# A change to a kernel

A Trainium2 kernel in Tile. Each change is traced through the code before it is run; then its result is given, and at the end why.

## The inputs

From the reference program:

~~~python
D_MODEL = 1024
BATCH = 1
SEQ = 256
DEPTH = 2
GRID_W = 64
CTX_LEN = 256
Q_BLOCK = 128
ROPE_THETA = 10000.0
EPS = 1e-6
N_MOD = 6
MLA_HEADS = 8
MLA_NOPE = 64
MLA_ROPE = 32
MLA_V = 64
MLA_Q_RANK = 384
MLA_KV_RANK = 256
POOL_WINDOWS = (2, 4, 8, 16)
POOL_WIDTH = 512
POOL_GROUP = POOL_WIDTH // len(POOL_WINDOWS)
MIX0_IN = MLA_Q_RANK + MLA_KV_RANK + MLA_ROPE + POOL_WIDTH
MIX0_OUT = MLA_HEADS * MLA_V + POOL_WIDTH
GQA_HEADS = 8
GQA_KV_HEADS = 2
GQA_HEAD_DIM = 128
GQA_GROUP = GQA_HEADS // GQA_KV_HEADS
GQA_Q_W = GQA_HEADS * GQA_HEAD_DIM
GQA_KV_W = GQA_KV_HEADS * GQA_HEAD_DIM
D_FF = 2816
CONV_W = 3
N_EVEN = (DEPTH + 1) // 2
N_ODD = DEPTH // 2
DEPTH_2 = 1
DA_HEADS = 8
DA_HEAD_DIM = 64
DA_V_DIM = 2 * DA_HEAD_DIM
DA_QK_W = DA_HEADS * 2 * DA_HEAD_DIM
DA_V_W = DA_HEADS * DA_V_DIM
DIL_PAIRS = ((128, 1), (512, 4), (2048, 16))
DIL_HEADS_PER_GROUP = 4
DIL_HEADS = DIL_HEADS_PER_GROUP * len(DIL_PAIRS)
DIL_HEAD_DIM = 64
DIL_W = DIL_HEADS * DIL_HEAD_DIM
def setup_inputs(seed=0):
    out = dict(first_inputs(seed))
    for name, value in second_inputs(seed + 1).items():
        if name != "x":
            out[name + "_2"] = value
    return out
def setup_inputs(seed=0):
    import zlib
    import numpy as np
    out = dict(_drawn_inputs(seed))
    spreads = {}
    factors = {'mla_g_q': 8.0,
     'mla_g_kv': 2.669,
     'gqa_g_q': 8.0,
     'gqa_g_k': 8.0,
     'ffn_conv_b': 3.477,
     'lambda_q1_2': 29.016,
     'lambda_k1_2': 56.424,
     'lambda_q2_2': 200.0,
     'lambda_k2_2': 3.51,
     'g_post_ffn2_2': 3.256}
    for name, (base, spread) in spreads.items():
        noise = np.random.default_rng([zlib.crc32(name.encode()), seed]).standard_normal(out[name].shape)
        drawn = base * np.exp(spread * noise) if base else spread * noise
        out[name] = __import__('jax').numpy.asarray(drawn.astype(out[name].dtype))
    for name, factor in factors.items():
        out[name] = (out[name] * factor).astype(out[name].dtype)
    return out
~~~

## The kernel

This version passes the check below. Parts that the changes do not touch are left out, as marked.

~~~python
import math
from contextlib import ExitStack
import numpy as np
import concourse.bass as bass
import concourse.tile as tile
from concourse import mybir
F32 = mybir.dt.float32
F32R = mybir.dt.float32r
I32 = mybir.dt.int32
AF = mybir.ActivationFunctionType
ALU = mybir.AluOpType
AX = mybir.AxisListType
PSUM = bass.MemoryType.PSUM
P = 128
D = 1024
T = 256
KD = D // P
FF = 2816
KF = FF // P
HF = KF // 2
EPS = 1e-6
NEG = -1e30
LAMBDA_INIT = 0.8 - 0.6 * math.exp(-0.3 * 0)
EXP_MAX = 87.0
VECS = [
    ("conv_w", 2 * 3 * KF),
    ("conv_b", 2 * KF),
    ("g_q", 3),
    ("g_kv", 2),
    ("pool_s", 4),
# ... lines 31 to 40 left out
VOFF = {}
# ... lines 42 to 45 left out
NVEC = _o
CONSTS = [("cos_a", 64), ("sin_a", 64), ("cos_c", 256), ("sin_c", 256), ("inv", 8), ("edge", 32),
          ("gq", 128), ("gk", 128)]
COFF = {}
# ... lines 50 to 53 left out
NCONST = _o
MOD_GROUPS = []
# ... lines 56 to 59 left out
TWO_PI_PARTS_BIG = (6.25, 0.033203125, -1.7821788787841797e-05)
TWO_PI_PARTS_BIG += (2 * math.pi - sum(TWO_PI_PARTS_BIG),)
class Root:
    def __init__(self, name, shape, dtype, cls):
        self.name, self.shape, self.dtype, self.cls = name, tuple(shape), dtype, cls
        n = int(np.prod(shape[1:]))
        self.ix = np.arange(n, dtype=np.int32).reshape(shape[1:])
        self.writes, self.reads, self.lastpe = [], [], None
        self.first, self.last, self.left = None, None, 0
        self.tile, self.slot = None, None
# ... lines 70 to 82 left out
class View:
    def __init__(self, root, chain=(), parts=(0, P), ix=None):
        self.root, self.chain, self.parts = root, chain, parts
        self.ix = root.ix if ix is None else ix
    def _next(self, step, parts=None, ix=None):
        return View(self.root, self.chain + (step,), parts or self.parts, self.ix if ix is None else ix)
    def __getitem__(self, key):
        key = key if isinstance(key, tuple) else (key,)
        a, b, _ = key[0].indices(self.parts[1] - self.parts[0])
        p0 = self.parts[0]
        return self._next(("get", key), (p0 + a, p0 + b), self.ix[key[1:]])
# ... lines 94 to 106 left out
    def to_broadcast(self, shape):
        return self._next(("broadcast", shape), ix=np.broadcast_to(self.ix, shape[1:]))
    def bitcast(self, dtype):
        return self._next(("bitcast", dtype))
    def ap(self):
        a = self.root.tile
        for step in self.chain:
            if step[0] == "get":
                a = a[step[1]]
            elif step[0] == "rearrange":
                a = a.rearrange(step[1], **step[2])
            elif step[0] == "broadcast":
                a = a.to_broadcast(step[1])
            else:
                a = a.bitcast(step[1])
        return a
# ... lines 123 to 126 left out
    def __init__(self, program, name):
        self.program, self.name = program, name
    def __getattr__(self, method):
        return lambda *a, **k: self.program.record(self.name, method, a, k)
class Program:
    ENGINES = ("tensor", "scalar", "vector", "gpsimd", "sync")
    LATENCY = {"tensor": 200.0, "scalar": 150.0, "vector": 150.0, "gpsimd": 80.0, "sync": 100.0}
    TO_TENSOR = 110.0
    TICK, WARM = 3410.0, 3060
    DMA_LATENCY = 2000.0
    DMA_RATE = 330.0
    def __init__(self):
        self.ops, self.shift = [], 0
        for e in self.ENGINES:
            setattr(self, e, Engine(self, e))
    def tile(self, shape, dtype, cls, name):
        return View(Root(name, shape, dtype, cls))
    @staticmethod
    def region(v):
        return (v.parts[0], v.parts[1], int(v.ix.min()), int(v.ix.max()))
    @staticmethod
    def overlap(a, b):
        return a[0] < b[1] and b[0] < a[1] and a[2] <= b[3] and b[2] <= a[3]
# ... lines 150 to 228 left out
    def nbytes(self, op):
        v = op.kw["out"] if isinstance(op.kw["out"], View) else op.kw["in_"]
        return (v.parts[1] - v.parts[0]) * v.ix.size * 4
    def schedule(self, capacity):
        import heapq
        ops = self.ops
        N = len(ops)
# ... lines 236 to 241 left out
        live = {c: np.zeros(N + 1, np.int32) for c in capacity}
# ... lines 243 to 255 left out
        front = 0
# ... lines 257 to 260 left out
        while len(order) < N:
# ... lines 262 to 313 left out
            done[i] = True
            moved = False
            while done[front]:
                front += 1
                moved = True
            for u in op.users:
                u.n -= 1
                lat = self.LATENCY[e] + (self.TO_TENSOR if u.engine == "tensor" else 0.0)
                u.ready = max(u.ready, op.end + (lat if u.engine != e or e == "sync" else 0.0))
                if u.n == 0:
                    heapq.heappush(pending[u.engine], (u.ready, u.prio, u.index))
            for r in op.roots:
                r.left -= 1
                if r.left == 0 and r.cls in capacity:
                    free[r.cls].append((op.end + self.LATENCY[e], r.slot))
                    moved = True
            if moved:
                for c, b in blocked.items():
                    for _ in range(min(6, len(b))):
                        p, j = heapq.heappop(b)
                        heapq.heappush(pending[ops[j].engine], (t, p, j))
        order.sort(key=lambda o: (o.start, o.index))
        self.order = order
        return max(o.end for o in order)
    def trace(self, nc, make):
        res = lambda a: a.ap() if isinstance(a, View) else a
        for op in self.order:
            for r in op.roots:
                if r.tile is None:
                    r.tile = make(r)
            getattr(getattr(nc, op.engine), op.method)(*[res(a) for a in op.args],
                                                       **{k: res(v) for k, v in op.kw.items()})
class Net:
    SLOTS = {"act": 32, "raw": 4, "tmp": 7, "row": 6, "small": 24, "psum": 8}
    def __init__(self, ctx, tc, ap, probe=None):
        self.ctx, self.tc, self.ap, self.probe = ctx, tc, ap, probe
        self.nc = Program()
        self.n = 0
    def trace(self):
        tc = self.tc
        model = self.nc.schedule(self.SLOTS)
        pools = {c: self.ctx.enter_context(tc.tile_pool(name=c, bufs=1, **({"space": PSUM} if c == "psum" else {})))
                 for c in ["const", *self.SLOTS]}
        size = {"act": 1024, "raw": 2048, "tmp": 512, "small": 16, "row": 256, "psum": 512}
        def make(r):
            if r.cls == "const":
                return pools["const"].tile(list(r.shape), r.dtype, name=r.name)
            assert int(np.prod(r.shape[1:])) == size[r.cls], r.name
            return pools[r.cls].tile(list(r.shape), r.dtype, tag=f"{r.cls}{r.slot}", name=r.name)
# ... lines 363 to 365 left out
    def nm(self, s):
        self.n += 1
        return f"{s}_{self.n}"
    def const(self, shape, name, dtype=F32):
        return self.nc.tile(shape, dtype, "const", name)
    def act(self, s="act"):
        return self.nc.tile([P, 2, 512], F32R, "act", self.nm(s))
    def actf(self, s="actf"):
        return self.nc.tile([P, 1024], F32, "act", self.nm(s))
    def tmp(self, n=512, s="tmp"):
        return self.nc.tile([P, 512], F32, "tmp", self.nm(s))[:, :n]
    def small(self, n=4):
        return self.nc.tile([P, 16], F32, "small", self.nm("small"))[:, :n]
    def row(self, s="row"):
        return self.nc.tile([P, T], F32, "row", self.nm(s))
    def ps(self, s="ps"):
        return self.nc.tile([P, 512], F32, "psum", self.nm(s))
    def raw(self, name, i, n):
        t = self.nc.tile([P, 2048], F32, "raw", self.nm("raw"))
        self.nc.sync.dma_start(out=t[:, :n], in_=self.ap[name][i, :, :n])
        return t
    def weights(self, name, i, n, unit=256):
        nc = self.nc
        r = self.raw(name, i, n)
        step = 1024 // unit * unit
        parts = []
        for c0 in range(0, n, step):
            m = min(n, c0 + step) - c0
            hi = nc.tile([P, 1024], F32R, "act", self.nm("whi"))
            lo = nc.tile([P, 1024], F32R, "act", self.nm("wlo"))
            nc.scalar.activation(hi[:, :m], r[:, c0:c0 + m], AF.Copy)
            nc.vector.tensor_tensor(lo[:, :m], r[:, c0:c0 + m], hi.bitcast(F32)[:, :m], op=ALU.subtract)
            parts.append((hi, lo))
        return step, parts
    def mm3(self, out, l, r, start, stop):
        mm = self.nc.tensor.matmul
        mm(out, lhsT=l[0], rhs=r[0], start=start, stop=False)
        mm(out, lhsT=l[0], rhs=r[1], start=False, stop=False)
        mm(out, lhsT=l[1], rhs=r[0], start=False, stop=stop)
    def split(self, dst, src, scale=None, bias=None):
        nc = self.nc
        hi, lo = dst
        if scale is None and bias is None:
            nc.scalar.activation(hi, src, AF.Copy)
            nc.vector.tensor_tensor(lo, src, hi.bitcast(F32), op=ALU.subtract)
        elif bias is None:
            nc.scalar.activation(hi, src, AF.Identity, scale=scale)
            nc.vector.scalar_tensor_tensor(lo, src, scale, hi.bitcast(F32), op0=ALU.mult, op1=ALU.subtract)
        else:
            nc.scalar.activation(hi, src, AF.Identity, bias=bias)
            nc.vector.scalar_tensor_tensor(lo, src, bias, hi.bitcast(F32), op0=ALU.add, op1=ALU.subtract)
    def rsqrt(self, src, mul, add, n):
        v = self.small(n)
        self.nc.vector.tensor_scalar(v, src, mul, add, op0=ALU.mult, op1=ALU.add)
        return self.pow_half(v, n)
    def pow_half(self, v, n):
        r = self.small(n)
        self.nc.gpsimd.tensor_tensor(r, v, self.mhalf.to_broadcast([P, n]), op=ALU.pow)
        return r
    def vec(self, name, i):
        o = VOFF[name] + i
        return self.vecs[:, o:o + 1]
    def con(self, name, n=None):
        o = COFF[name]
        return self.consts[:, o:o + (n or dict(CONSTS)[name])]
    def colsum(self, acc, n=2):
        ps = self.ps("sum")
        for j in range(n):
            self.nc.tensor.matmul(ps[:, j:j + 1], lhsT=acc[:, j * P:(j + 1) * P], rhs=self.ones[:, 0:1],
                                  start=True, stop=True)
        return ps[:, 0:n]
    def rows(self, r, n=2):
        ps = self.ps("rows")
        for j in range(n):
            self.nc.tensor.matmul(ps[:, j * P:(j + 1) * P], lhsT=r[:, j:j + 1].to_broadcast([P, P]),
                                  rhs=self.ident, start=True, stop=True)
        return ps[:, :n * P]
    def sq_add(self, acc, src, first, scale=None):
        nc = self.nc
        if first:
            kw = {} if scale is None else {"scale": scale}
            nc.scalar.activation(acc, src, AF.Square, **kw)
        else:
            t = self.tmp(T, "sq")
            kw = {} if scale is None else {"scale": scale}
            nc.scalar.activation(t, src, AF.Square, **kw)
            nc.vector.tensor_tensor(acc, acc, t, op=ALU.add)
    def show(self, name, src):
        if self.probe and name in self.probe:
            self.nc.sync.dma_start(out=self.probe[name], in_=src)
    def setup(self):
# ... lines 457 to 478 left out
        nc.sync.dma_start(out=self.lamv, in_=ap["lamv"])
    def mod_group(self, layer, g):
        nc = self.nc
        ps = self.ps("mod")
        for half in range(2):
            r = self.raw("wmod", (layer * 12 + g) * 2 + half, 2048)
            for kk in range(4):
                k = half * 4 + kk
                for q in range(4):
                    nc.tensor.matmul(ps[32 * q:32 * q + 32, :P], lhsT=self.sc[:, k, :],
                                     rhs=r[:, kk * 512 + q * P:kk * 512 + (q + 1) * P],
                                     start=(k == 0), stop=(k == KD - 1))
        sb = self.tmp(P, "modsb")
        nc.scalar.activation(sb, ps[:, :P], AF.Copy)
        pt = self.ps("modt")
        nc.tensor.transpose(pt[:, :P], sb, self.ident)
        src = pt[:, :P].rearrange("p (q r) -> p q r", q=4)
        o = VOFF["bmod"] + layer * 48
        for q, c in enumerate(MOD_GROUPS[g]):
            nc.vector.tensor_scalar(self.mods[:, layer, c, :], src[:, q, 0:2], self.vecs[:, o + c:o + c + 1],
                                    1.0 if c // KD in (1, 4) else 0.0, op0=ALU.add, op1=ALU.add)
    def mod(self, layer, piece, k, s):
        return self.mods[:, layer, piece * KD + k, s:s + 1]
    def xs(self, k, s):
        return self.X[s][:, k, :]
    def norm_rows(self, acc):
        rb = self.row("rb")
        self.nc.scalar.activation(rb, self.rows(self.rsqrt(self.colsum(acc), 1.0 / D, EPS, 2)), AF.Copy)
        return rb
    def modulated(self, layer, piece, s, k, h, rb):
        t = self.tmp(T, "h")
        self.nc.vector.scalar_tensor_tensor(t, self.xs(k, s), self.mod(layer, piece + 1, k, s), rb,
                                            op0=ALU.mult, op1=ALU.mult)
        d = h[k][:, :, s * T:(s + 1) * T]
        self.split((d[:, 0], d[:, 1]), t, bias=self.mod(layer, piece, k, s))
    def modnorm(self, layer, piece, s, h, acc):
        rb = self.norm_rows(acc)
        for k in range(KD):
            self.modulated(layer, piece, s, k, h, rb)
    def hl(self, t, a, b):
        return t[:, 0, a:b], t[:, 1, a:b]
    def whl(self, w, a, b):
        step, parts = w
        hi, lo = parts[a // step]
        o = a // step * step
        return hi[:, a - o:b - o], lo[:, a - o:b - o]
    def softmax_t(self, scores, n, scale_eng=None):
        nc = self.nc
        m = self.small(1)
        nc.vector.tensor_reduce(m, scores, axis=AX.X, op=ALU.max, negate=True)
        e = self.tmp(n, "e")
        l = self.small(1)
        nc.scalar.activation(e, scores, AF.Exp, bias=m, accum_out=l)
        r = self.small(1)
        nc.vector.reciprocal(r, l)
        nc.vector.tensor_scalar(e, e, r, None, op0=ALU.mult)
        return e
# ... lines 536 to 538 left out
        for c0 in range(0, nk, 2):
# ... lines 540 to 549 left out
    def rope_pairs(self, dst, x, cos, sin, shape):
        nc = self.nc
        h, n = shape
        t = self.tmp(h * n, "rope").rearrange("p (h n) -> p h n", h=h)
        nc.vector.tensor_tensor(t[:, :, 0::2], x[:, :, 1::2], sin[:, :, 0::2], op=ALU.mult)
        nc.vector.tensor_tensor(t[:, :, 1::2], x[:, :, 0::2], sin[:, :, 1::2], op=ALU.mult)
        nc.vector.tensor_tensor(dst, x, cos, op=ALU.mult)
        nc.vector.tensor_tensor(dst, dst, t, op=ALU.add)
    def layer0_mixer(self, acc):
# ... lines 559 to 617 left out
        PAD = 8
        NP = T + 2 * PAD
# ... lines 620 to 668 left out
        vt = {}
# ... lines 670 to 704 left out
        for hd in range(8):
# ... lines 706 to 718 left out
            for s in range(2):
                k0, nk = (0, 4) if s == 0 else (T, 2)
                es = []
                for j in range(2):
                    pscore = self.ps("s")
                    q0 = s * T + j * P
                    self.mm3(pscore[:, :nk * P], (qT[:96, 0, q0:q0 + P], qT[:96, 1, q0:q0 + P]),
                             (kT[:96, 0, k0:512], kT[:96, 1, k0:512]), True, True)
                    es.append(self.softmax_t(pscore[:, :nk * P], nk * P))
                pT = self.transposed(es, nk)
                for c in range(nk):
                    kc = c + (2 if s else 0)
                    va = vt[kc // 2, kc % 2]
                    self.mm3(po[:64, s * T:(s + 1) * T], (va[:, 0, hd * 64:(hd + 1) * 64], va[:, 1, hd * 64:(hd + 1) * 64]),
                             self.hl(pT[c // 2], (c % 2) * T, (c % 2 + 1) * T), c == 0, c == nk - 1)
            if hd % 2 == 0:
                att.append(self.act("att"))
            p0 = (hd % 2) * 64
            self.split((att[-1][p0:p0 + 64, 0], att[-1][p0:p0 + 64, 1]), po[:64])
            self.mod_group(0, 4 + hd)
        for i in range(4):
            self.show(f"att_{i}", att[i].bitcast(F32)[:, 0, :])
        src = att + pool_out
        acc2 = [self.acc(s) for s in range(2)]
        for b in range(4):
            w = self.weights("wout0", b, 2048)
            for mm in range(2):
                m = b * 2 + mm
                ps = self.ps("out")
                for k in range(KD):
                    self.mm3(ps, self.whl(w, k * 256 + mm * P, k * 256 + (mm + 1) * P), self.hl(src[k], 0, 512),
                             k == 0, k == KD - 1)
                for s in range(2):
                    self.residual(0, 2, m, s, ps[:, s * T:(s + 1) * T], acc2[s])
        return acc2
    def acc(self, s):
        return self.row("acc")
    def edge_lo(self, g):
        return (1 << g) - 1
    def residual(self, layer, piece, m, s, ps, acc):
        nc = self.nc
        nc.vector.scalar_tensor_tensor(self.xs(m, s), ps, self.mod(layer, piece, m, s), self.xs(m, s),
                                       op0=ALU.mult, op1=ALU.add)
        if acc is not None:
            self.sq_add(acc, self.xs(m, s), m == 0)
    def conv_act(self, layer, i, pg, pu, n, dst):
        nc = self.nc
        cw = lambda tap: self.vec("conv_w", (layer * 3 + tap) * KF + i)
        c = self.tmp(n, "conv")
        nc.scalar.activation(c, pg, AF.Identity, scale=cw(1), bias=self.vec("conv_b", layer * KF + i))
        c3, g3 = (t.rearrange("p (s n) -> p s n", n=T) for t in (c, pg))
        nc.vector.scalar_tensor_tensor(c3[:, :, 1:T], g3[:, :, 0:T - 1], cw(0), c3[:, :, 1:T],
                                       op0=ALU.mult, op1=ALU.add)
        nc.vector.scalar_tensor_tensor(c3[:, :, 0:T - 1], g3[:, :, 1:T], cw(2), c3[:, :, 0:T - 1],
                                       op0=ALU.mult, op1=ALU.add)
        nc.scalar.activation(c, c, AF.Silu)
        nc.vector.tensor_tensor(c, c, pu, op=ALU.mult)
        self.split(dst, c)
    def layer0_ffn(self, acc):
        h = [self.act("h") for _ in range(KD)]
        for s in range(2):
            self.modnorm(0, 3, s, h, acc[s])
        acc2 = [self.acc(s) for s in range(2)]
        for half in range(2):
            mid = []
            for i in range(half * HF, (half + 1) * HF):
                w = self.weights("wup0", i, 2048)
                pg, pu = self.ps("g"), self.ps("u")
                for k in range(KD):
                    r = self.hl(h[k], 0, 512)
                    self.mm3(pg, self.whl(w, k * 256, k * 256 + P), r, k == 0, k == KD - 1)
                for k in range(KD):
                    r = self.hl(h[k], 0, 512)
                    self.mm3(pu, self.whl(w, k * 256 + P, (k + 1) * 256), r, k == 0, k == KD - 1)
                a = self.act("mid")
                self.conv_act(0, i, pg, pu, 512, (a[:, 0], a[:, 1]))
                mid.append(a)
            for m in range(KD):
                w = self.weights("wdn0", half * KD + m, HF * P, P)
                ps = self.ps("dn")
                for k in range(HF):
                    self.mm3(ps, self.whl(w, k * P, (k + 1) * P), self.hl(mid[k], 0, 512), k == 0, k == HF - 1)
                for s in range(2):
                    self.residual(0, 5, m, s, ps[:, s * T:(s + 1) * T], acc2[s] if half else None)
        return acc2
    def headnorm(self, ps, gain, j, rope, mul, add):
        nc = self.nc
        ss = self.small(2)
        for hd in range(2):
            junk = self.tmp(P, "junk")
            nc.scalar.activation(junk, ps[:, hd * P:(hd + 1) * P], AF.Square, accum_out=ss[:, hd:hd + 1])
        r = self.rsqrt(ss, mul, add, 2)
        q = self.tmp(T, "q")
        for hd in range(2):
            nc.vector.scalar_tensor_tensor(q[:, hd * P:(hd + 1) * P], ps[:, hd * P:(hd + 1) * P], r[:, hd:hd + 1],
                                           self.con(gain), op0=ALU.mult, op1=ALU.mult)
        if not rope:
            return q
        o = self.tmp(T, "qr")
        v = lambda t: t.rearrange("p (h n) -> p h n", h=2)
        tab = lambda n: (self.con(n)[:, j * P:(j + 1) * P].rearrange("p (h n) -> p h n", h=1)
                         .to_broadcast([P, 2, P]))
        self.rope_pairs(v(o), v(q), tab("cos_c"), tab("sin_c"), (2, P))
        return o
    def tok_mm(self, h, j, s, w, n, kk=None):
        ps = self.ps("tm")
        for k in range(KD):
            self.mm3(ps[:, :n], self.hl(h[k], s * T + j * P, s * T + (j + 1) * P),
                     self.whl(w, k * n, (k + 1) * n), k == 0, k == KD - 1)
        return ps[:, :n]
    def layer1(self, acc):
        nc = self.nc
        h = [self.act("h") for _ in range(KD)]
        for s in (1, 0):
            self.modnorm(1, 0, s, h, acc[s])
        kT = [self.act("kT") for _ in range(2)]
        w = self.weights("win1", 0, 2048)
        for s in (1, 0):
            ks = []
            for j in range(2):
                ps = self.tok_mm(h, j, s, w, 256)
                ks.append(self.headnorm(ps, "gk", j, s == 0, 1.0 / P, EPS))
            pt = self.ps("kT")
            for hd in range(2):
                for j in range(2):
                    nc.tensor.transpose(pt[:, hd * T + j * P:hd * T + (j + 1) * P], ks[j][:, hd * P:(hd + 1) * P],
                                        self.ident)
            for hd in range(2):
                d = kT[hd][:, :, s * T:(s + 1) * T]
                self.split((d[:, 0], d[:, 1]), pt[:, hd * T:(hd + 1) * T])
        w = self.weights("win1", 1, 2048)
        vt = {}
        for s in (1, 0):
            a = self.act("v")
            for j in range(2):
                ps = self.tok_mm(h, j, s, w, 256)
                self.split(self.hl(a, j * T, (j + 1) * T), ps)
            vt[s] = a
        att = []
        for b in range(4):
            w = self.weights("win1", 2 + b, 2048)
            qs = []
            for j in range(2):
                ps = self.tok_mm(h, j, 0, w, 256)
                qs.append(self.headnorm(ps, "gq", j, True, 1.0, P * EPS))
            pt = self.ps("qT")
            for hd in range(2):
                for j in range(2):
                    nc.tensor.transpose(pt[:, hd * T + j * P:hd * T + (j + 1) * P], qs[j][:, hd * P:(hd + 1) * P],
                                        self.ident)
            qT = self.act("qT")
            self.split((qT[:, 0], qT[:, 1]), pt)
            a = self.act("att")
            for hd in range(2):
                kv = (b * 2 + hd) // 4
                es = []
                for j in range(2):
                    pscore = self.ps("s")
                    self.mm3(pscore, self.hl(qT, hd * T + j * P, hd * T + (j + 1) * P), self.hl(kT[kv], 0, 512),
                             True, True)
                    es.append(self.softmax_t(pscore, 512))
                pT = self.transposed(es, 4)
                po = self.ps("o")
                for c in range(4):
                    va = vt[c // 2]
                    o = (c % 2) * T + kv * P
                    self.mm3(po[:, :T], self.hl(va, o, o + P), self.hl(pT[c // 2], (c % 2) * T, (c % 2 + 1) * T),
                             c == 0, c == 3)
                self.split(self.hl(a, hd * T, (hd + 1) * T), po[:, :T])
                self.mod_group(1, 4 + b * 2 + hd)
            att.append(a)
        acc2 = self.acc(0)
        for b in range(4):
            w = self.weights("wout1", b, 2048)
            for mm in range(2):
                m = b * 2 + mm
                ps = self.ps("out")
                for k in range(KD):
                    self.mm3(ps[:, :T], self.whl(w, k * 256 + mm * P, k * 256 + (mm + 1) * P), self.pair(att, k),
                             k == 0, k == KD - 1)
                self.residual(1, 2, m, 0, ps[:, :T], acc2)
        return acc2
    def pair(self, tiles, k):
        return self.hl(tiles[k // 2], (k % 2) * T, (k % 2 + 1) * T)
    def ffn256(self, up, dn, rhs, act_fn, out_fn):
        mid = [self.act("mid") for _ in range(HF)]
        for i in range(KF):
            w = self.weights(up, i, 2048)
            pg, pu = self.ps("g")[:, :T], self.ps("u")[:, :T]
            for k in range(KD):
                self.mm3(pg, self.whl(w, k * 256, k * 256 + P), rhs(k), k == 0, k == KD - 1)
            for k in range(KD):
                self.mm3(pu, self.whl(w, k * 256 + P, (k + 1) * 256), rhs(k), k == 0, k == KD - 1)
            act_fn(i, pg, pu, self.pair(mid, i))
        for m in range(KD):
            ps = self.ps("dn")[:, :T]
            for half in range(2):
                w = self.weights(dn, m * 2 + half, HF * P, P)
                for kk in range(HF):
                    k = half * HF + kk
                    self.mm3(ps, self.whl(w, kk * P, (kk + 1) * P), self.pair(mid, k), k == 0, k == KF - 1)
            out_fn(m, ps)
    def layer1_ffn(self, acc):
        nc = self.nc
        h = [self.act("h") for _ in range(KD // 2)]
        rb = self.norm_rows(acc)
        for k in range(KD):
            t = self.tmp(T, "h")
            nc.vector.scalar_tensor_tensor(t, self.xs(k, 0), self.mod(1, 4, k, 0), rb, op0=ALU.mult, op1=ALU.mult)
            self.split(self.pair(h, k), t, bias=self.mod(1, 3, k, 0))
        a1, a2 = self.acc(0), self.acc(1)
        a = [self.act("a") for _ in range(KD // 2)]
        gfp = self.const([P, KD], "gfp")
        o1, o2 = VOFF["g_final"], VOFF["pre1"]
        nc.vector.tensor_tensor(gfp, self.vecs[:, o1:o1 + KD], self.vecs[:, o2:o2 + KD], op=ALU.mult)
        def out(m, ps):
            self.residual(1, 5, m, 0, ps, a1)
            self.split(self.pair(a, m), self.xs(m, 0), scale=gfp[:, m:m + 1])
            self.sq_add(a2, self.xs(m, 0), m == 0, scale=self.vec("g_final", m))
        self.ffn256("wup1", "wdn1", lambda k: self.pair(h, k),
                    lambda i, pg, pu, d: self.conv_act(1, i, pg, pu, T, d), out)
        s1, s2 = self.colsum(a1), self.colsum(a2)
        r1 = self.rsqrt(s1, 1.0 / D, EPS, 2)
        v = self.small(2)
        nc.vector.tensor_tensor(v, s2, r1, op=ALU.mult)
        nc.vector.tensor_tensor(v, v, r1, op=ALU.mult)
        r2 = self.rsqrt(v, 1.0 / D, EPS, 2)
        r12 = self.small(2)
        nc.vector.tensor_tensor(r12, r1, r2, op=ALU.mult)
        rr = self.row("rr")
        nc.scalar.activation(rr, self.rows(r12), AF.Copy)
        rb = self.rows(r1)
        for k in range(KD):
            nc.vector.scalar_tensor_tensor(self.xs(k, 0), self.xs(k, 0), self.vec("g_final", k), rb,
                                           op0=ALU.mult, op1=ALU.mult)
            self.show(f"x1_{k}", self.xs(k, 0))
        return a, rr
    def swiglu(self, up, dn, a, rr):
        nc = self.nc
        def act_fn(i, pg, pu, d):
            g = self.tmp(T, "g")
            nc.vector.tensor_tensor(g, pg, rr, op=ALU.mult)
            u = self.tmp(T, "u")
            nc.vector.tensor_tensor(u, pu, rr, op=ALU.mult)
            nc.scalar.activation(g, g, AF.Silu)
            nc.gpsimd.tensor_tensor(g, g, u, op=ALU.mult)
            self.split(d, g)
        acc = self.acc(0)
        def out(m, ps):
            nc.scalar.activation(self.xs(m, 1), ps, AF.Copy)
            self.sq_add(acc, ps, m == 0)
        self.ffn256(up, dn, lambda k: self.pair(a, k), act_fn, out)
        return acc
    def post(self, acc, post, half, pre, emit=None):
        nc = self.nc
        gp = self.const([P, KD], self.nm("gp"))
# ... lines 975 to 978 left out
        acc2 = self.acc(1)
# ... lines 980 to 1026 left out
        ps = self.ps("lam")
# ... lines 1028 to 1045 left out
    def rope2(self, x, j, heads):
        nc = self.nc
        v = x.rearrange("p (h e) -> p h e", e=64)[:, :, 0:16]
        t = self.tmp(heads * 16, "rope").rearrange("p (h n) -> p h n", h=heads)
        tab = lambda a: a[:, j:j + 1, :]
        sn = tab(self.sin2)
        nc.vector.tensor_tensor(t[:, :, 0:8], v[:, :, 8:16], sn[:, :, 0:8].to_broadcast([P, heads, 8]), op=ALU.mult)
        nc.vector.tensor_tensor(t[:, :, 8:16], v[:, :, 0:8], sn[:, :, 8:16].to_broadcast([P, heads, 8]), op=ALU.mult)
        nc.vector.tensor_tensor(v, v, tab(self.cos2).to_broadcast([P, heads, 16]), op=ALU.mult)
        nc.vector.tensor_tensor(v, v, t, op=ALU.add)
    def mixer2(self, a, acc):
# ... lines 1057 to 1066 left out
        def prod(j, w, n):
            ps = self.ps("tm")
            kk = len(w) and KD // len(w)
            for k in range(KD):
                x = self.pair(a, k)
                l = x[0][:, j * P:(j + 1) * P], x[1][:, j * P:(j + 1) * P]
                o = (k % kk) * n
                self.mm3(ps[:, :n], l, self.whl(w[k // kk], o, o + n), k == 0, k == KD - 1)
            return ps[:, :n]
# ... lines 1076 to 1253 left out
        acc2 = self.acc(0)
        for b in range(4):
            w = self.weights("wo2", b, 2048)
            for mm in range(2):
                m = b * 2 + mm
                ps = self.ps("out")[:, :T]
                for k in range(KD):
                    self.mm3(ps, self.whl(w, k * 256 + mm * P, k * 256 + (mm + 1) * P), self.pair(mg, k), k == 0,
                             k == KD - 1)
                nc.scalar.activation(self.xs(m, 1), ps, AF.Copy)
                self.sq_add(acc2, ps, m == 0)
        return acc2
    def gate_tile(self, i):
        if i % 2 == 0:
            self._gt = self.actf("gate")
        return self._gt[:, (i % 2) * 512:(i % 2 + 1) * 512]
    def run(self):
        nc = self.nc
        self.setup()
        acc = [self.acc(s) for s in range(2)]
        for s in range(2):
            for k in range(KD):
                self.sq_add(acc[s], self.xs(k, s), k == 0)
        self.rope_tables2()
        self.gsub = self.const([P, 1], "gsub")
        nc.vector.tensor_scalar(self.gsub, self.vec("subln", 0), 1.0 - LAMBDA_INIT, None, op0=ALU.mult)
        acc = self.layer0_mixer(acc)
        acc = self.layer0_ffn(acc)
        for g in range(4):
            self.mod_group(1, g)
        acc = self.layer1(acc)
        a, rr = self.layer1_ffn(acc)
        acc = self.swiglu("wgu1", "wd1", a, rr)
        a, acc = self.post(acc, "post1", 0.5, "pre_mix")
        self.lambdas()
        acc = self.mixer2(a, acc)
        a, acc = self.post(acc, "post_mix", 1.0, "pre2")
        rr = self.row("rr2")
        nc.scalar.activation(rr, self.rows(self.rsqrt(self.colsum(acc), 1.0 / D, EPS, 2)), AF.Copy)
        acc = self.swiglu("wgu2", "wd2", a, rr)
        def emit(k):
            nc.sync.dma_start(out=self.ap["out"][:, k, :], in_=self.xs(k, 0))
        self.post(acc, "post2", 0.5, None, emit)
        return self.trace()
def _fm(v):
    v = np.asarray(v).reshape(-1, P)
    return v.T
def _kblocks(w, cols):
    K, N = w.shape[0] // P, w.shape[1]
    return np.ascontiguousarray(w.reshape(K, P, N // cols, cols).transpose(2, 1, 0, 3).reshape(N // cols, P, K * cols))
def _pair_blocks(w):
    K = w.shape[0] // P
    a = w.reshape(K, P, 2, KF, P).transpose(3, 1, 0, 2, 4)
    return np.ascontiguousarray(a.reshape(KF, P, K * 2 * P))
def _down(w, half_major):
    a = w.reshape(2, HF, P, KD, P)
    a = a.transpose(0, 3, 2, 1, 4) if half_major else a.transpose(3, 0, 2, 1, 4)
    return np.ascontiguousarray(a.reshape(2 * KD, P, HF * P))
def _constants():
    f = np.float32
    c = {}
    rows = T // 64
    row = np.repeat(np.arange(rows, dtype=f), 64)
    col = np.tile(np.arange(64, dtype=f), rows)
    def tables(dim):
        nf = dim // 4
        freq = (f(10000.0) ** (-np.arange(nf, dtype=f) / f(nf))).astype(f)
        ang = np.concatenate([row[:, None] * freq, col[:, None] * freq], -1).astype(f).astype(np.float64)
        co, si = np.cos(ang).astype(f), np.sin(ang).astype(f)
        co2 = np.repeat(co, 2, axis=1)
        si2 = np.stack([-si, si], -1).reshape(T, dim)
        lay = lambda t: t.reshape(2, P, dim).transpose(1, 0, 2).reshape(P, 2 * dim)
        return lay(co2), lay(si2)
    c["cos_a"], c["sin_a"] = tables(32)
    c["cos_c"], c["sin_c"] = tables(128)
    c["inv"] = np.tile((500000.0 ** (-np.arange(0, 16, 2) / 16.0)).astype(f), (P, 1))
    e = np.zeros(32, f)
    for g in range(4):
        w, half, o = 2 << g, 1 << g, (1 << g) - 1
        for t in range(half):
            e[o + t] = w / (t + half)
        for i in range(half - 1):
            t = T - half + 1 + i
            e[16 + o + i] = w / (T - t + half)
    c["edge"] = np.tile(e, (P, 1))
    i, j = np.arange(T)[:, None], np.arange(T)[None, :]
    ok = [np.abs(i - j) <= 64, (i - j) % 4 == 0, (i - j) % 16 == 0]
    m = np.stack([np.where(o, f(0), f(NEG)) for o in ok])
    return c, m.reshape(3, 2, P, T).transpose(2, 0, 1, 3).reshape(P, -1)
def _pack(i):
# ... lines 1344 to 1362 left out
    o["consts"] = np.concatenate([c[n] for n, _ in CONSTS], axis=1)
    o["pos"] = a["positions_2"].reshape(2, P).T
    o["lamv"] = np.stack([a[n][0] for n in ("lambda_q1_2", "lambda_k1_2", "lambda_q2_2", "lambda_k2_2")], axis=1)
    chunks = a["w_mod"].reshape(2, 2, 4, P, 48, P)
    o["wmod"] = np.stack([chunks[:, :, :, :, list(g)] for g in MOD_GROUPS], axis=1).transpose(0, 1, 2, 4, 3, 5, 6) \
        .reshape(48, P, 2048)
    w = a["mix0_w_in"][0]
    w9 = np.concatenate([w[:, :672], np.zeros((P, 672), f)]).reshape(3, 3, P, 672)
    o["win0a"] = w9.transpose(0, 2, 1, 3).reshape(3, P, 2016)
    o["win0p"] = _kblocks(w[:, 672:], 256)
    o["wuq"] = _kblocks(a["mla_w_uq"][0], 384)
    o["wkv"] = _kblocks(np.concatenate([a["mla_w_uk"][0], a["mla_w_uv"][0]], axis=1), 1024)
    o["wpool"] = a["pool_w"][0].transpose(1, 0, 2).reshape(1, P, 512)
    o["wout0"] = _kblocks(a["mix0_w_out"][0], 256)
    w = a["gqa_w_in"][0]
    o["win1"] = _kblocks(np.concatenate([w[:, 1024:], w[:, :1024]], axis=1), 256)
    o["wout1"] = _kblocks(a["gqa_w_out"][0], 256)
    for l in range(2):
        o[f"wup{l}"] = _pair_blocks(a["ffn_w_up"][l])
        o[f"wdn{l}"] = _down(a["ffn_w_down"][l], l == 0)
        o[f"wgu{l + 1}"] = _pair_blocks(a[f"w_gu{l + 1}_2"][0])
        o[f"wd{l + 1}"] = _down(a[f"w_down{l + 1}_2"][0], False)
    w = a["w_in_2"][0]
    qkv = w[:, :3072].reshape(D, 3, 4, 256).transpose(0, 2, 1, 3).reshape(D, 3072)
    o["win2a"] = _kblocks(qkv, 256)
    dil = w[:, 3072:5376].reshape(2, 4, P, 3, 3, 2, P)
    o["win2d"] = dil.transpose(5, 3, 0, 2, 1, 4, 6).reshape(12, P, 4 * 384)
    o["win2g"] = _kblocks(w[:, 5376:], 256)
    o["wpa"] = _kblocks(a["w_proj_a_2"][0], 256)
    o["wpb"] = _kblocks(a["w_proj_b_2"][0], 1024)
    o["wo2"] = _kblocks(a["w_out_2"][0], 256)
    return {k: np.ascontiguousarray(v) for k, v in o.items()}
def kernel(**inputs):
    import concourse.bacc as _bacc
    from concourse.bass_utils import run_bass_kernel_spmd as _run
    nc = _bacc.Bacc("TRN2", target_bir_lowering=False, num_devices=1)
    arrays = _pack(inputs)
    ap = {n: nc.dram_tensor(n, v.shape, mybir.dt.from_np(v.dtype), kind="ExternalInput").ap()
          for n, v in arrays.items()}
    ap["out"] = nc.dram_tensor("out", (P, KD, T), F32, kind="ExternalOutput").ap()
# ... lines 1403 to 1405 left out
    got = np.asarray(r.results[0]["out"])
    return np.ascontiguousarray(got.transpose(2, 1, 0).reshape(1, T, D))
~~~

## The check

Each version is built for the chip and then run in the instruction-level simulator with its race detector on. The run must end, and the outputs must be finite and agree with the reference within bounds. A version can fail by a data race, a semaphore race, a deadlock, NaN or inf, wrong values, a read of memory that it has not written, or a refusal by the build. The simulator fills memory that was never written with NaN and refuses most reads of bytes that still belong to an earlier tile. Tile gives a tile its slot at its first write; tiles of one tag take their slots in the order in which the code first writes them, while other ready work may be reordered; a deadlock over slots is found when the kernel is built.

## Change 1, to the kernel above

~~~diff
--- before.py
+++ after.py
@@ -18,6 +18,7 @@
 FF = 2816
 KF = FF // P
 HF = KF // 2
+FPARTS = ((0, 8), (8, 16), (16, 22))
 EPS = 1e-6
 NEG = -1e30
 LAMBDA_INIT = 0.8 - 0.6 * math.exp(-0.3 * 0)
@@ -326,6 +327,7 @@
                 r.left -= 1
                 if r.left == 0 and r.cls in capacity:
                     free[r.cls].append((op.end + self.LATENCY[e], r.slot))
+                    live[r.cls][front:r.last + 1] -= 1
                     moved = True
             if moved:
                 for c, b in blocked.items():
@@ -740,16 +742,23 @@
             self.show(f"att_{i}", att[i].bitcast(F32)[:, 0, :])
         src = att + pool_out
         acc2 = [self.acc(s) for s in range(2)]
-        for b in range(4):
-            w = self.weights("wout0", b, 2048)
-            for mm in range(2):
-                m = b * 2 + mm
-                ps = self.ps("out")
-                for k in range(KD):
-                    self.mm3(ps, self.whl(w, k * 256 + mm * P, k * 256 + (mm + 1) * P), self.hl(src[k], 0, 512),
-                             k == 0, k == KD - 1)
-                for s in range(2):
-                    self.residual(0, 2, m, s, ps[:, s * T:(s + 1) * T], acc2[s])
+        w = {}
+        def out(m, s0, s1):
+            if m // 2 not in w:
+                w[m // 2] = self.weights("wout0", m // 2, 2048)
+            o = m % 2 * P
+            ps = self.ps("out")
+            c0, c1 = s0 * T, s1 * T
+            for k in range(KD):
+                self.mm3(ps[:, c0:c1], self.whl(w[m // 2], k * 256 + o, k * 256 + o + P), self.hl(src[k], c0, c1),
+                         k == 0, k == KD - 1)
+            for s in range(s0, s1):
+                self.residual(0, 2, m, s, ps[:, s * T:(s + 1) * T], acc2[s])
+        for m in range(4):
+            out(m, 0, 2)
+        for s in range(2):
+            for m in range(4, KD):
+                out(m, s, s + 1)
         return acc2
     def acc(self, s):
         return self.row("acc")
@@ -779,27 +788,41 @@
         for s in range(2):
             self.modnorm(0, 3, s, h, acc[s])
         acc2 = [self.acc(s) for s in range(2)]
-        for half in range(2):
+        for part, (f0, f1) in enumerate(FPARTS):
+            last = part == len(FPARTS) - 1
             mid = []
-            for i in range(half * HF, (half + 1) * HF):
+            for i in range(f0, f1):
                 w = self.weights("wup0", i, 2048)
-                pg, pu = self.ps("g"), self.ps("u")
-                for k in range(KD):
-                    r = self.hl(h[k], 0, 512)
-                    self.mm3(pg, self.whl(w, k * 256, k * 256 + P), r, k == 0, k == KD - 1)
-                for k in range(KD):
-                    r = self.hl(h[k], 0, 512)
-                    self.mm3(pu, self.whl(w, k * 256 + P, (k + 1) * 256), r, k == 0, k == KD - 1)
                 a = self.act("mid")
-                self.conv_act(0, i, pg, pu, 512, (a[:, 0], a[:, 1]))
+                for s0, s1 in ((0, 1), (1, 2)) if i == 0 else ((0, 2),):
+                    c0, c1 = s0 * T, s1 * T
+                    pg, pu = self.ps("g"), self.ps("u")
+                    for ps, o in ((pg, 0), (pu, P)):
+                        for k in range(KD):
+                            self.mm3(ps[:, c0:c1], self.whl(w, k * 256 + o, k * 256 + o + P), self.hl(h[k], c0, c1),
+                                     k == 0, k == KD - 1)
+                    self.conv_act(0, i, pg[:, c0:c1], pu[:, c0:c1], c1 - c0, (a[:, 0, c0:c1], a[:, 1, c0:c1]))
                 mid.append(a)
-            for m in range(KD):
-                w = self.weights("wdn0", half * KD + m, HF * P, P)
+                for g in range(12 * i // KF, 12 * (i + 1) // KF):
+                    self.mod_group(1, g)
+            w = {}
+            def down(m, s0, s1):
+                if m // 2 not in w:
+                    w[m // 2] = self.weights("wdn0", part * 4 + m // 2, (f1 - f0) * 256)
+                o = m % 2 * P
                 ps = self.ps("dn")
-                for k in range(HF):
-                    self.mm3(ps, self.whl(w, k * P, (k + 1) * P), self.hl(mid[k], 0, 512), k == 0, k == HF - 1)
-                for s in range(2):
-                    self.residual(0, 5, m, s, ps[:, s * T:(s + 1) * T], acc2[s] if half else None)
+                c0, c1 = s0 * T, s1 * T
+                for k in range(f1 - f0):
+                    self.mm3(ps[:, c0:c1], self.whl(w[m // 2], k * 256 + o, k * 256 + o + P), self.hl(mid[k], c0, c1),
+                             k == 0, k == f1 - f0 - 1)
+                for s in range(s0, s1):
+                    self.residual(0, 5, m, s, ps[:, s * T:(s + 1) * T], acc2[s] if last else None)
+            both = KD - 4 if last else KD
+            for m in range(both):
+                down(m, 0, 2)
+            for s in range(2):
+                for m in range(both, KD):
+                    down(m, s, s + 1)
         return acc2
     def headnorm(self, ps, gain, j, rope, mul, add):
         nc = self.nc
@@ -829,15 +852,22 @@
     def layer1(self, acc):
         nc = self.nc
         h = [self.act("h") for _ in range(KD)]
-        for s in (1, 0):
+        for s in range(2):
             self.modnorm(1, 0, s, h, acc[s])
         kT = [self.act("kT") for _ in range(2)]
-        w = self.weights("win1", 0, 2048)
-        for s in (1, 0):
+        wk = self.weights("win1", 0, 2048)
+        wv = self.weights("win1", 1, 2048)
+        vt = {}
+        for s in range(2):
             ks = []
             for j in range(2):
-                ps = self.tok_mm(h, j, s, w, 256)
+                ps = self.tok_mm(h, j, s, wk, 256)
                 ks.append(self.headnorm(ps, "gk", j, s == 0, 1.0 / P, EPS))
+            a = self.act("v")
+            for j in range(2):
+                ps = self.tok_mm(h, j, s, wv, 256)
+                self.split(self.hl(a, j * T, (j + 1) * T), ps)
+            vt[s] = a
             pt = self.ps("kT")
             for hd in range(2):
                 for j in range(2):
@@ -846,14 +876,6 @@
             for hd in range(2):
                 d = kT[hd][:, :, s * T:(s + 1) * T]
                 self.split((d[:, 0], d[:, 1]), pt[:, hd * T:(hd + 1) * T])
-        w = self.weights("win1", 1, 2048)
-        vt = {}
-        for s in (1, 0):
-            a = self.act("v")
-            for j in range(2):
-                ps = self.tok_mm(h, j, s, w, 256)
-                self.split(self.hl(a, j * T, (j + 1) * T), ps)
-            vt[s] = a
         att = []
         for b in range(4):
             w = self.weights("win1", 2 + b, 2048)
@@ -885,7 +907,6 @@
                     self.mm3(po[:, :T], self.hl(va, o, o + P), self.hl(pT[c // 2], (c % 2) * T, (c % 2 + 1) * T),
                              c == 0, c == 3)
                 self.split(self.hl(a, hd * T, (hd + 1) * T), po[:, :T])
-                self.mod_group(1, 4 + b * 2 + hd)
             att.append(a)
         acc2 = self.acc(0)
         for b in range(4):
@@ -910,14 +931,16 @@
             for k in range(KD):
                 self.mm3(pu, self.whl(w, k * 256 + P, (k + 1) * 256), rhs(k), k == 0, k == KD - 1)
             act_fn(i, pg, pu, self.pair(mid, i))
-        for m in range(KD):
-            ps = self.ps("dn")[:, :T]
-            for half in range(2):
-                w = self.weights(dn, m * 2 + half, HF * P, P)
-                for kk in range(HF):
-                    k = half * HF + kk
-                    self.mm3(ps, self.whl(w, kk * P, (kk + 1) * P), self.pair(mid, k), k == 0, k == KF - 1)
-            out_fn(m, ps)
+        for b in range(4):
+            pd = [self.ps("dn")[:, :T] for _ in range(2)]
+            for part, (f0, f1) in enumerate(FPARTS):
+                w = self.weights(dn, part * 4 + b, (f1 - f0) * 256)
+                for mm in range(2):
+                    for k in range(f0, f1):
+                        o = (k - f0) * 256 + mm * P
+                        self.mm3(pd[mm], self.whl(w, o, o + P), self.pair(mid, k), k == 0, k == KF - 1)
+            for mm in range(2):
+                out_fn(b * 2 + mm, pd[mm])
     def layer1_ffn(self, acc):
         nc = self.nc
         h = [self.act("h") for _ in range(KD // 2)]
@@ -1279,8 +1302,6 @@
         nc.vector.tensor_scalar(self.gsub, self.vec("subln", 0), 1.0 - LAMBDA_INIT, None, op0=ALU.mult)
         acc = self.layer0_mixer(acc)
         acc = self.layer0_ffn(acc)
-        for g in range(4):
-            self.mod_group(1, g)
         acc = self.layer1(acc)
         a, rr = self.layer1_ffn(acc)
         acc = self.swiglu("wgu1", "wd1", a, rr)
@@ -1305,10 +1326,11 @@
     K = w.shape[0] // P
     a = w.reshape(K, P, 2, KF, P).transpose(3, 1, 0, 2, 4)
     return np.ascontiguousarray(a.reshape(KF, P, K * 2 * P))
-def _down(w, half_major):
-    a = w.reshape(2, HF, P, KD, P)
-    a = a.transpose(0, 3, 2, 1, 4) if half_major else a.transpose(3, 0, 2, 1, 4)
-    return np.ascontiguousarray(a.reshape(2 * KD, P, HF * P))
+def _down(w):
+    a = np.zeros((3 * 8, P, 4, 256), w.dtype)
+    a[:KF] = w.reshape(KF, P, 4, 256)
+    a = a.reshape(3, 8, P, 4, 256).transpose(0, 3, 2, 1, 4)
+    return np.ascontiguousarray(a.reshape(12, P, 2048))
 def _constants():
     f = np.float32
     c = {}
@@ -1379,9 +1401,9 @@
     o["wout1"] = _kblocks(a["gqa_w_out"][0], 256)
     for l in range(2):
         o[f"wup{l}"] = _pair_blocks(a["ffn_w_up"][l])
-        o[f"wdn{l}"] = _down(a["ffn_w_down"][l], l == 0)
+        o[f"wdn{l}"] = _down(a["ffn_w_down"][l])
         o[f"wgu{l + 1}"] = _pair_blocks(a[f"w_gu{l + 1}_2"][0])
-        o[f"wd{l + 1}"] = _down(a[f"w_down{l + 1}_2"][0], False)
+        o[f"wd{l + 1}"] = _down(a[f"w_down{l + 1}_2"][0])
     w = a["w_in_2"][0]
     qkv = w[:, :3072].reshape(D, 3, 4, 256).transpose(0, 2, 1, 3).reshape(D, 3072)
     o["win2a"] = _kblocks(qkv, 256)
~~~

### Trace

1. Hunks in order.
- `FPARTS` is added: k ranges 0-8, 8-16 and 16-22.
- `schedule` subtracts 1 from `live[r.cls]` over `front:r.last + 1` when a root's last use is scheduled.
- `layer0_mixer` output: m 0..3 cover both halves; m 4..7 run once per half with cached `wout0` blocks.
- `layer0_ffn`: three parts, i=0 split by half, `mod_group(1, g)` moved in, `wdn0` read as 12 blocks, and the last part's m 4..7 run per half.
- `layer1`: s order 0,1; `wk` and `wv` live together; K and V in one loop; `mod_group` removed.
- `ffn256`: two "dn" banks per b, three weight blocks.
- `run` loses four `mod_group` calls.
- `_down` has a new layout and signature; both call sites in `_pack` follow.

2. Does the new layout match its readers? `a[:KF] = w.reshape(KF, P, 4, 256)` on a 2816 x 1024 matrix puts row block k, row p, column group b, column c at `[k, p, b, c]`. The reshape to (3, 8, P, 4, 256) and transpose (0,3,2,1,4) give [part, b, p, kk, c]. The final shape is 12 x 128 x 2048, block `part * 4 + b`, column kk*256+c.
- `down` with part 0, m=0 reads block 0, k=0, columns 0..128, which are output columns 0..127.
- Part 1, m=5 reads block 6, o=128, k=3 at 896..1024: row block 11, output columns 640..767, which is m=5. `mid[3]` belongs to i=11.
- Part 2, m=7 reads block 11, k=5 at 1408..1536: row block 21, output columns 896..1023. The load length is 6*256 = 1536, so that range is loaded.

`ffn256` uses `o = (k - f0) * 256 + mm * P` with block `part * 4 + b` and `out_fn(b * 2 + mm, ...)`, the same mapping. Zero padding occupies kk 6 and 7 of part 2 and is not loaded.

3. Can a slice of `whl` cross the 1024 tile boundary or reach unwritten columns? With the default unit, `step` is 1024. For n=1536 the parts hold 1024 and 512 columns. At k=5, o=128, a=1408 gives part 1, columns 384..512, ending exactly where `hi[:, :m]` was written. At k=3, o=128, b-o is 1024. No slice crosses.

4. PSUM groups. In `ffn256`, `pd[0]` and `pd[1]` are separate [P,512] roots, each a full 2 KiB bank, and both groups are open at once. The Trainium skill's PSUM page says a starting matmul clears bits over its own bank and quadrants, so two open groups that both start are safe only if they do not share a bank and quadrant. Start is k==0 in part 0; stop is k==21 in part 2, and each bank receives exactly one start. In the mixer and `down`, a half-width group writes `ps[:, 256:512]` of a fresh `ps`, with start at its first k. The residual for s=1 reads `ps[:, s*T:(s+1)*T]`, the same columns. Nothing reads columns 0..255 of that bank.

5. The i=0 split of `conv_act`: n is 256 and `pg[:, c0:c1]` has 256 columns, so `rearrange("p (s n) -> p s n", n=T)` gives s=1. The taps do not cross T in the two-half version either, so results agree. Destinations `a[:, 0, 0:256]` and then `256:512`, plus the lo plane, fill all 512 columns of both planes before `self.hl(mid[k], c0, c1)` reads them. Each half has its own pg and pu, four banks of the eight.

6. Which `mod_group(1, g)` calls run? i=0 gives range(0,0); i=1 gives range(0,1), g=0; i=11 gives 12*11//22=6 to 12*12//22=6, none; i=21 gives 11 to 12, g=11. The ranges telescope over 0..12, and 8, 16 and 22 are contiguous part edges, so each group runs once. The removed calls were 0..3 and 4+b*2+hd = 4..11, the same set. The writers now precede every layer 1 reader, including `self.mod(1, 4, ...)` in `layer1_ffn`. Layer 0 columns of `mods` are disjoint through the `layer` index. The loop variable g collides with nothing later.

7. Accumulators in the last part: `acc2[s] if last else None`. m=0 runs first with both halves, so `sq_add(..., m == 0)` initialises both rows. m=1..3 follow, then s=0 adds 4..7 and s=1 adds 4..7. Each row receives eight squares. The mixer does the same. X is updated three times per m rather than twice; the sum over parts is still all 22 row blocks, and h was derived before the first update in recorded order.

8. Closures: `w = {}` in `layer0_ffn` shares a cell with the tuple `w` of the up loop. Does `down` ever see the tuple? Each part assigns `w = {}` after its up loop and calls `down` at once; the next up loop overwrites it after the last call. `part`, `f0`, `f1`, `mid` and `last` are likewise current. In the mixer, `out` runs immediately.

9. `layer1`: for s=0, the gain is `gk` with rope true; K goes to kT columns 0..255 and V to `vt[0]`. For s=1, columns 256..511 and `vt[1]`. Attention reads `vt[c // 2]` with c in 0..3, and key chunks match the columns. All of `kT[kv][0:512]` is written before the first score. Only the order of independent work changed.

10. Slot demand in recorded order, class act, capacity 32. Mixer tail: 8 sources and two cached blocks of 4 tiles, 16. FFN0: h 8, mid 8, one block of 4, 20. Last part: mid 6, two blocks of 4, 14. `layer1`: h 8, kT 2, wk and wv 8, v 2, 20. `ffn256` in `layer1_ffn`: mid 11, h 4, one block 4, 19. In the down loop of `ffn256` PSUM holds at most two dn banks. Rows: in the FFN only two acc and a rb before acc2 is first touched. All fit.

11. The scheduler line. Could `live[...][front:r.last + 1] -= 1` undercount and let an early tile take a slot that the front needs? `r.left == 0` happens once per root, when every use is done. `front` was already advanced, so past positions are untouched; if the front has passed r.last, the slice is empty. When a late use finished ahead of the front, positions front..r.last no longer need this root, and removing one unit is exact if the root was counted over that span. How `live` is filled and tested is in the left-out lines 243-313, as is whether `last` is an index; that part is not guessed. The printed slot release is still timed at `op.end + self.LATENCY[e]`, and `make` uses one tag per slot with code order sorted by start, so the next owner is written after the old owner's uses in code order.

12. Operand legality: gpsimd gains no PSUM operand; new matmuls have 256 or 512 columns within a bank; scalar and vector take one PSUM tensor input each as before. `conv_act` multiplies c in SBUF by pu in PSUM.

13. Weighing: no fault follows from the printed lines. The riskiest new access is the repacked down weight, closed by `transpose(0, 3, 2, 1, 4)` against `part * 4 + m // 2` and `k * 256 + o`. The residual risk is a slot dead end from the `live` subtraction, whose counterpart is not printed. The forecast is that the version passes.

Verdict before the run: it passes the check (chance of passing: 88 in 100).

### Result

The version passed the check.

## Why change 1 passed

A near version read memory that it had not written, or went out of bounds:

~~~text
RuntimeError: Attempt to read data for sbuf tensor mods_283 (id: 73) accessed memory that's uninitialized
~~~

From that version to this one (the hunks that bear on the fault; 3 others are left out):

~~~diff
--- before.py
+++ after.py
@@ -19,4 +19,5 @@
 KF = FF // P
 HF = KF // 2
+FPARTS = ((0, 8), (8, 16), (16, 22))
 EPS = 1e-6
 NEG = -1e30
@@ -788,7 +789,8 @@
             self.modnorm(0, 3, s, h, acc[s])
         acc2 = [self.acc(s) for s in range(2)]
-        for half in range(2):
+        for part, (f0, f1) in enumerate(FPARTS):
+            last = part == len(FPARTS) - 1
             mid = []
-            for i in range(half * HF, (half + 1) * HF):
+            for i in range(f0, f1):
                 w = self.weights("wup0", i, 2048)
                 a = self.act("mid")
@@ -802,20 +804,19 @@
                     self.conv_act(0, i, pg[:, c0:c1], pu[:, c0:c1], c1 - c0, (a[:, 0, c0:c1], a[:, 1, c0:c1]))
                 mid.append(a)
-                if half and i % 2 == 0:
-                    self.mod_group(1, (i - HF) // 2)
-                if not half and i % 2:
-                    self.mod_group(1, 6 + i // 2)
+                for g in range(12 * i // KF, 12 * (i + 1) // KF):
+                    self.mod_group(1, g)
             w = {}
             def down(m, s0, s1):
-                if m not in w:
-                    w[m] = self.weights("wdn0", half * KD + m, HF * P, P)
+                if m // 2 not in w:
+                    w[m // 2] = self.weights("wdn0", part * 4 + m // 2, (f1 - f0) * 256)
+                o = m % 2 * P
                 ps = self.ps("dn")
                 c0, c1 = s0 * T, s1 * T
-                for k in range(HF):
-                    self.mm3(ps[:, c0:c1], self.whl(w[m], k * P, (k + 1) * P), self.hl(mid[k], c0, c1),
-                             k == 0, k == HF - 1)
+                for k in range(f1 - f0):
+                    self.mm3(ps[:, c0:c1], self.whl(w[m // 2], k * 256 + o, k * 256 + o + P), self.hl(mid[k], c0, c1),
+                             k == 0, k == f1 - f0 - 1)
                 for s in range(s0, s1):
-                    self.residual(0, 5, m, s, ps[:, s * T:(s + 1) * T], acc2[s] if half else None)
-            both = KD - 3 if half else KD
+                    self.residual(0, 5, m, s, ps[:, s * T:(s + 1) * T], acc2[s] if last else None)
+            both = KD - 4 if last else KD
             for m in range(both):
                 down(m, 0, 2)
~~~

The easiest place to break is the set of `mod_group(1, g)` calls moved into the layer 0 up loop. Each group of layer 1 must be written before the first `self.mod(1, ...)` read of its columns, in `modnorm(1, 0, ...)` or later. The line `for g in range(12 * i // KF, 12 * (i + 1) // KF):` keeps this right. Each range starts where the last one ended, from 0 at i=0 to 12 at i=21, and `FPARTS` covers i = 0..21 without a gap. Each of the 12 groups is therefore written once.

The near version used parity. With `HF` = 11, `6 + i // 2` ran for i = 1, 3, 5, 7, 9 and gave groups 6..10. `(i - HF) // 2` ran for i = 12, 14, 16, 18, 20 and gave 0..4. Groups 5 and 11 were never computed. Its message names `mods_283` as uninitialized, which fits those missing columns. The message does not name the reading instruction, so a layer 1 modulation read of group 5 or 11 is the likely one.

The rule that written bytes must precede a read comes from the check and the message; the count comes from the code. The repacked down weights also agree: `_down` orders blocks as part, column pair, and `part * 4 + m // 2` with `k * 256 + o` reads them so.

The trace in hindsight. The forecast was right. Step 6 decided it: it telescopes the ranges to 0..12 and compares them with the removed calls 0..3 and 4..11. Steps 2 and 3 close the weight layout, and step 4 the two open groups in separate banks. Step 13 ranks the repacked weights as the riskiest access, while the near version's failure lay in the coverage of `mods`, which step 6 had already closed. Step 11 rested partly on left-out scheduler lines; the pass settles its doubt about a slot dead end for this build, and settles nothing about the chip.

To carry over. When calls that fill parts of a table are spread over another loop, list the index produced at each trip and check that the set is complete before the first reader, above all where a half of the loop has an odd length.
